# A change to a kernel

A Trainium2 kernel in raw Bass. Each change is traced through the code before it is run; then its result is given, and at the end why.

## The inputs

From the reference program:

~~~python
D_MODEL = 1024
BATCH = 1
SEQ = 256
DEPTH = 2
GRID_W = 64
CTX_LEN = 256
HEAD_DIM = D_MODEL // 16
N_ATT_HEADS = 6
N_ATT_KV = 2
N_NA_HEADS = 4
N_RET_HEADS = 6
ATT_Q = N_ATT_HEADS * HEAD_DIM
ATT_KV = N_ATT_KV * HEAD_DIM
NA_W = N_NA_HEADS * HEAD_DIM
RET_W = N_RET_HEADS * HEAD_DIM
MIX_W = ATT_Q + NA_W + RET_W
IN_COLS = ATT_Q + 2 * ATT_KV + 3 * NA_W + 4 * RET_W
Q_BLOCK = 128
NA_WIN_ROWS = 8
NA_WIN_COLS = 16
RET_CHUNK = 128
ROPE_THETA = 10000.0
N_EXPERTS = 16
N_EXPERT_GROUPS = 4
TOP_GROUPS = 1
TOP_K = 2
D_EXPERT = 512
EPS = 1e-6
NEG_INF = -1e30
kernel_name = 'hybrid_diffusion_trunk'
_drawn_inputs = setup_inputs
def setup_inputs(seed: int = 0) -> dict:
    key = jax.random.key(seed)
    ks = jax.random.split(key, 21)
    nrm = jax.random.normal
    f = jnp.float32
    sd = D_MODEL ** -0.5
    decay_init = jnp.log(2.0 ** (5.0 + jnp.arange(N_RET_HEADS, dtype=f)) - 1.0)
    return {
        'x': nrm(ks[0], (BATCH, SEQ, D_MODEL), f),
        'c': nrm(ks[1], (BATCH, D_MODEL), f),
        'ctx': nrm(ks[2], (BATCH, CTX_LEN, D_MODEL), f),
        'c_ctx': nrm(ks[3], (D_MODEL,), f),
        'w_ada': nrm(ks[4], (DEPTH, D_MODEL, 6 * D_MODEL), f) * (0.5 * sd),
        'b_ada': 0.02 * nrm(ks[5], (DEPTH, 6 * D_MODEL), f),
        'norm1_g': 1.0 + 0.02 * nrm(ks[6], (DEPTH, D_MODEL), f),
        'norm2_g': 1.0 + 0.02 * nrm(ks[7], (DEPTH, D_MODEL), f),
        'w_in': nrm(ks[8], (DEPTH, D_MODEL, IN_COLS), f) * sd,
        'q_norm_g': 1.0 + 0.02 * nrm(ks[9], (DEPTH, HEAD_DIM), f),
        'k_norm_g': 1.0 + 0.02 * nrm(ks[10], (DEPTH, HEAD_DIM), f),
        'na_rpb': 0.1 * nrm(ks[11], (DEPTH, N_NA_HEADS, 2 * NA_WIN_ROWS - 1, 2 * NA_WIN_COLS - 1), f),
        'ret_decay': decay_init[None, None, :] + 0.05 * nrm(ks[12], (DEPTH, 2, N_RET_HEADS), f),
        'mix_g': 1.0 + 0.02 * nrm(ks[13], (DEPTH, MIX_W), f),
        'w_out': nrm(ks[14], (DEPTH, MIX_W, D_MODEL), f) * MIX_W ** -0.5,
        'w_router': nrm(ks[15], (D_MODEL, N_EXPERTS), f) * sd,
        'b_router': 0.01 * nrm(ks[16], (N_EXPERTS,), f),
        'w_exp1': nrm(ks[17], (DEPTH, N_EXPERTS, D_MODEL, D_EXPERT), f) * sd,
        'w_exp3': nrm(ks[18], (DEPTH, N_EXPERTS, D_MODEL, D_EXPERT), f) * sd,
        'w_exp2': nrm(ks[19], (DEPTH, N_EXPERTS, D_EXPERT, D_MODEL), f) * D_EXPERT ** -0.5,
        'final_g': 1.0 + 0.02 * nrm(ks[20], (D_MODEL,), f),
    }
def setup_inputs(seed=0):
    import zlib
    import numpy as np
    out = dict(_drawn_inputs(seed))
    spreads = {}
    factors = {'q_norm_g': 8.0, 'k_norm_g': 8.0, 'na_rpb': 2.988, 'mix_g': 2.745, 'final_g': 2.939}
    for name, (base, spread) in spreads.items():
        noise = np.random.default_rng([zlib.crc32(name.encode()), seed]).standard_normal(out[name].shape)
        drawn = base * np.exp(spread * noise) if base else spread * noise
        out[name] = __import__('jax').numpy.asarray(drawn.astype(out[name].dtype))
    for name, factor in factors.items():
        out[name] = (out[name] * factor).astype(out[name].dtype)
    return out
~~~

## The kernel

This version passes the check below. Parts that the changes do not touch are left out, as marked.

~~~python
from contextlib import ExitStack
import numpy as np
import concourse.bass as bass
from concourse import mybir
F32 = mybir.dt.float32
F32R = mybir.dt.float32r
I32 = mybir.dt.int32
U32 = mybir.dt.uint32
ALU = mybir.AluOpType
ACT = mybir.ActivationFunctionType
X_AXIS = mybir.AxisListType.X
P = 128
D = 1024
DEPTH = 2
KD = D // P
SEQ = 256
CTX = 256
NT = (SEQ + CTX) // P
LT = SEQ // P
HD = 64
GRID_W = 64
IN_COLS = 2944
# ... lines 23 to 27 left out
HALF = 512
# ... lines 29 to 31 left out
N_Q, N_K, N_V = 640, 896, 1152
R_Q, R_K, R_V, R_G = 1408, 1792, 2176, 2560
# ... lines 34 to 39 stand in the diff
ADA_RET = range(6, 12)
ADA_MERGE = [range(12, 14), range(21, 22)]
ADA_ROUTE = [range(14, 16), range(22, 23)]
ADA_SLOTS = [range(16, 20), range(23, 24)]
ADA_COMBINE = range(20, 21)
_ada_first = [0] * (DEPTH * N_ADA)
WIN0, WOUT0, MOE0 = [0] * DEPTH, [0] * DEPTH, [0] * DEPTH
STREAM = [("ada", ADA_START), ("ada", ADA_NORM), ("win", 0), ("ada", ADA_RET), ("ada", ADA_MERGE[0]), ("wout", 0),
          ("ada", ADA_ROUTE[0]), ("ada", ADA_SLOTS[0]), ("moe", 0), ("ada", ADA_COMBINE), ("win", 1),
          ("ada", ADA_MERGE[1]), ("wout", 1), ("ada", ADA_ROUTE[1]), ("ada", ADA_SLOTS[1]), ("moe", 1)]
_b = 0
for _kind, _what in STREAM:
    if _kind == "ada":
        for _job in _what:
            _ada_first[_job] = _b
# ... lines 55 to 66 stand in the diff
    width = win_cols(n)
    if t < q_tiles(l):
        return [(0, width)]
    out = []
    for a, b in ((A_K, N_Q), (N_K, R_Q), (R_K, R_G)):
        a, b = max(a - n * HALF, 0), min(b - n * HALF, width)
# ... lines 73 to 81 stand in the diff
    for _what, _count in (("norm1", NT), ("merge", q_tiles(_l)), ("norm2", q_tiles(_l))):
        ROWS_BEFORE[_l, _what] = _n
        _n += _count
PAIRS = {
    "A": [(A_Q + 128 * i, True) for i in range(3)] + [(A_K, False)],
# ... lines 87 to 104 left out
UNITS = [units(l) for l in range(DEPTH)]
UNITS_BEFORE = [0, len(UNITS[0])]
# ... lines 107 to 113 left out
SCORE_BANK = [0, 1, 6]
# ... lines 115 to 155 left out
def trunk(nc, g, out):
    mod_d = nc.dram_tensor("mod_scratch", [DEPTH, 2, 6 * D], F32).ap()
    rpb_d = nc.dram_tensor("rpb_scratch", [DEPTH * 4 * 15, 128], F32).ap()
    near_d = nc.dram_tensor("bias_scratch", [DEPTH * 4 * 15, GRID_W, GRID_W], F32).ap()
    h2_d = [nc.dram_tensor(f"h2_scratch{l}", [q_tiles(l) * P, D], F32).ap() for l in range(DEPTH)]
    slot_d = [nc.dram_tensor(f"slot_token_scratch{l}", [P * SLOT_T[l], 1], U32).ap() for l in range(DEPTH)]
    y_d = [nc.dram_tensor(f"y_scratch{l}", [P * SLOT_T[l], D], F32).ap() for l in range(DEPTH)]
    with ExitStack() as ctx:
        def sb(name, shape, dt=F32):
            return ctx.enter_context(nc.sbuf_tensor("sb_" + name, shape, dt))
        def sem(name):
            return ctx.enter_context(nc.semaphore(name))
# ... lines 168 to 183 stand in the diff
        c_col = sb("c_col", [P, KD, 2])
        w_rt = sb("w_router", [P, KD, N_EXP])
        b_rt = sb("b_router", [P, N_EXP])
        qk_gain = sb("qk_gain", [P, DEPTH, 2, HD])
        lg = sb("log_decay", [P, 4, 2 * DEPTH * N_RH])
        lgt = sb("log_decay_tmp", [P, 2, 2 * DEPTH * N_RH])
        cols = sb("norm_cols", [P, 5, KD])
# ... lines 191 to 201 left out
        rowbuf = R2
# ... lines 203 to 210 left out
        ps = ctx.enter_context(nc.psum_tensor("ps", [P, 8, HALF], F32))
        w_full = [sem(f"w_full{i}") for i in range(RING)]
        w_used = sem("w_used")
        in_c, in_x, in_tables, in_const, in_decay = sem("in_c"), sem("in_x"), sem("in_tables"), sem("in_const"), sem("in_decay")
        in_rpb, rpb_out, bias_spread = sem("in_rpb"), sem("rpb_out"), sem("bias_spread")
        in_brow = [sem(f"in_brow{i}") for i in range(2)]
        mod_out = [sem(f"mod_out{i}") for i in range(2)]
        in_brow_first, mod_out_first = sem("in_brow_first"), sem("mod_out_first")
        in_cols, cols_ready = sem("in_cols"), sem("cols_ready")
        in_rows, in_mix, in_gate, in_bias = sem("in_rows"), sem("in_mix"), sem("in_gate"), sem("in_bias")
# ... lines 221 to 225 left out
        ov_w_in = [sem(f"ov_w_in{l}") for l in range(DEPTH)]
        ov_xg_in = [sem(f"ov_xg_in{l}") for l in range(DEPTH)]
        ov_y_out = [sem(f"ov_y_out{l}") for l in range(DEPTH)]
        fin_in, res_out = sem("fin_in"), sem("res_out")
        dve_step, act_step = sem("dve_step"), sem("act_step")
        pad_zero, eps_set = sem("pad_zero"), sem("eps_set")
        silu_c, decay_u, decay_ready = sem("silu_c"), sem("decay_u"), sem("decay_ready")
# ... lines 233 to 238 stand in the diff
        pair_mm, pair_act, pair_dve = sem("pair_mm"), sem("pair_act"), sem("pair_dve")
        score_mm, max_ready, probs_ready = sem("score_mm"), sem("max_ready"), sem("probs_ready")
# ... lines 241 to 251 left out
        ov_pe = [sem(f"ov_pe{l}") for l in range(DEPTH)]
        ov_act = [sem(f"ov_act{l}") for l in range(DEPTH)]
# ... lines 254 to 260 stand in the diff
            return R3[0:2, 1, (job % 2) * HALF:(job % 2 + 1) * HALF]
        def row_uses(job):
            return (job - N_FIRST) // 2 + 1
# ... lines 264 to 267 left out
        xg = [Z[:, 1024 * i:1024 * (i + 1)] for i in range(2)]
        xgT = [Z[:, 2048 + 1024 * i:3072 + 1024 * i].rearrange("p (k t) -> p k t", k=KD) for i in range(2)]
        s1 = Z[:, 4096:4608]
        act_sb = Z[:, 4608:5120]
# ... lines 272 to 277 stand in the diff
            eng.wait_ge(slots_ready, l + 1)
            n_ov = eng.value_load(ovinfo[0:1, 0:1], min_val=0, max_val=OV_MAX[0])
# ... lines 280 to 289 left out
        def _(sp):
            def load(b, dst, src):
                if b >= RING:
                    sp.wait_ge(w_used, b - RING + 1)
                sp.dma_start(dst, src).then_inc(full(b)[0], 16)
# ... lines 295 to 305 left out
            sp.dma_start(c_raw[:, 0, :], g["c"].rearrange("o (p k) -> p (o k)", k=KD)).then_inc(in_c, 16)
            sp.dma_start(c_raw[:, 1, :], g["c_ctx"].rearrange("(p k) -> p k", k=KD)).then_inc(in_c, 16)
            ada(ADA_START)
            ada(ADA_NORM)
            for l in range(DEPTH):
                for n in range(N_WIN):
                    if l == 0 and n == 0:
# ... lines 313 to 319 stand in the diff
                    ada(ADA_RET)
                ada(ADA_MERGE[l])
                for n in range(N_WOUT):
                    b = WOUT0[l] + n
                    load(b, slot(b).rearrange("p (k c) -> p k c", k=KD),
                         g["w_out"][l].rearrange("(p k) c -> p k c", k=KD)[:, :, n * HALF:(n + 1) * HALF])
# ... lines 326 to 329 left out
                def turn(e, b0, off):
                    for m, src in enumerate((w13(g["w_exp1"], l, e), w2(l, e - 1), w13(g["w_exp3"], l, e))):
                        b = b0 + m
                        sp.wait_ge(w_used, off + b - RING + 1)
                        sp.dma_start(slot(b), src).then_inc(full(b)[0], 16)
# ... lines 335 to 342 left out
                def ov_tile(t, n_ov):
                    eid = sp.value_load(ovinfo[0:1, 1 + t:2 + t], min_val=0, max_val=N_EXP - 1)
                    for m, src in enumerate((w13(g["w_exp1"], l, eid), w13(g["w_exp3"], l, eid), w2(l, eid))):
                        sp.dma_start(ring[:, m, :], src).then_inc(ov_w_in[l], 16)
                    sp.wait_ge(ov_pe[l], 4 * t + 4)
                    sp.nop()
                overflow(sp, l, ov_tile, lambda: sp.wait_ge(w_used, MOE0[l] + N_MOE))
# ... lines 350 to 352 left out
        def _(pe):
            mm, tp = nc.tensor.matmul, nc.tensor.transpose
            def ada(jobs, bank0=0):
                for job in jobs:
# ... lines 357 to 359 left out
                    pe.wait_ge(*full(b))
# ... lines 361 to 363 left out
                    last.then_inc(w_used, 1)
            def rows_transposed(n):
                pe.wait_ge(row_ready, n + 1)
                if n >= 2:
                    pe.wait_ge(rowT_act, n - 1)
                    pe.wait_ge(rowT_dve, n - 1)
                src = rowbuf[:, n % 2, :].rearrange("p (c k) -> p k c", k=KD)
                for half in range(2):
                    for q in range(4):
                        last = tp(ps[:, 2 + 2 * (n % 2) + half, q * P:(q + 1) * P], src[:, 4 * half + q, :], ident)
                    last.then_inc(rowT_mm, 1)
            def projection(l):
                first = ROWS_BEFORE[l, "norm1"]
# ... lines 377 to 402 stand in the diff
                    if job >= 4:
# ... lines 404 to 411 left out
            def attention(l):
                us, before = UNITS[l], UNITS_BEFORE[l]
                def scores(i):
# ... lines 415 to 417 left out
                    bank = ps[:, SCORE_BANK[n % 3], :]
# ... lines 419 to 531 left out
            def moe(l):
# ... lines 533 to 560 left out
                def y(e, i):
# ... lines 562 to 566 left out
                    for k in range(KF):
                        for half in range(2):
# ... lines 569 to 571 left out
                            w_hi, w_lo = w2_hi[:, k % 2, cols], w2_lo[:, k % 2, cols]
# ... lines 573 to 632 left out
            for l in range(DEPTH):
# ... lines 634 to 662 left out
                pe.sem_inc(w_used, N_WOUT)
# ... lines 664 to 676 left out
        NORMS_BEFORE = {(0, "norm1"): 0, (0, "norm2"): NT, (1, "norm1"): NT + q_tiles(0),
                        (1, "norm2"): 2 * NT + q_tiles(0), "final": 2 * NT + q_tiles(0) + q_tiles(1)}
# ... lines 679 to 682 left out
        def _(act):
            A = nc.scalar.activation
            step = [0]
            def square_sqrt(x, dst, k):
                A(dst, x, ACT.Square, accum_out=ss[:, k:k + 1]).then_inc(row_sq, 1)
                act.wait_ge(row_sq, k + 1)
                A(rstd[:, k:k + 1], ss[:, k:k + 1], ACT.Sqrt, bias=eps[:], scale=1.0 / D).then_inc(row_std, 1)
            def norm_stat(l, what, t):
                n, k = ROWS_BEFORE[l, what] + t, NORMS_BEFORE[l, what] + t
                if what == "norm2":
                    act.wait_ge(x_upd, 2 * (NT * l + t + 1))
                elif l:
# ... lines 695 to 700 stand in the diff
            def rows_moved(n, t):
                act.wait_ge(rowT_mm, 2 * n + 1)
                A(T[:, 0:4, t * P:(t + 1) * P], ps[:, 2 + 2 * (n % 2), :].rearrange("p (k c) -> p k c", k=4),
                  ACT.Copy).then_inc(rowT_act, 1)
# ... lines 705 to 715 stand in the diff
                    rows_moved(n + t, t)
                    if t + 2 < count:
                        norm_stat(l, what, t + 2)
            def attention(l):
                us, before = UNITS[l], UNITS_BEFORE[l]
                def exponentials(i):
                    n, cols = before + i, P * len(us[i]["keys"])
# ... lines 723 to 729 left out
                def transposed_moved(i):
# ... lines 731 to 734 left out
                    A(R2[:, 1, (n % 2) * HALF:(n % 2) * HALF + cols], ps[:, 2 + n % 2, 0:cols],
                      ACT.Copy).then_inc(pT_ev, 1)
# ... lines 737 to 741 left out
            def retention(l):
                lag, ahead = const("lag"), const("ahead")
                def decays(r):
# ... lines 745 to 749 left out
                    A(near, ahead, ACT.Exp, scale=lg[:, 0, f:f + 1]).then_inc(decay_exp, 1)
                    A(far, lag, ACT.Exp, bias=lg[:, 2, f:f + 1], scale=lg[:, 0, f:f + 1]).then_inc(decay_exp, 1)
                    if r:
                        act.wait_ge(w_ready, head)
                    A(T[:, 6, 0:LAGS], behind, ACT.Exp, scale=lg[:, 1, b:b + 1]).then_inc(decay_exp, 1)
                    A(T[:, 7, 0:LAGS], lag, ACT.Exp, bias=lg[:, 2, b:b + 1], scale=lg[:, 1, b:b + 1]).then_inc(decay_exp, 1)
                def moved(r):
                    head, nq = l * N_RH + r, q_tiles(l)
                    act.wait_ge(ro_mm, head + 1)
                    A(z[:, 0:nq, R_Q + HD * r:R_Q + HD * (r + 1)],
                      ps[:, 7 - 2 * (head % 2), 0:nq * HD].rearrange("p (t d) -> p t d", d=HD),
                      ACT.Copy).then_inc(ro_ev, 1)
# ... lines 762 to 772 left out
            def moe(l):
# ... lines 774 to 827 left out
            def ov_tile(l):
                def tile(t, _):
                    act.wait_ge(ov_pe[l], 4 * t + 1)
                    A(xgT[0], ps[:, 4:6, :].rearrange("p b (k c) -> p (b k) c", k=4), ACT.Copy).then_inc(ov_act[l], 1)
                    act.wait_ge(ov_pe[l], 4 * t + 2)
                    A(s1, ps[:, 0, :], ACT.Silu).then_inc(ov_act[l], 1)
                    act.wait_ge(ov_pe[l], 4 * t + 3)
                    A(ov_actT, ps[:, 6, :].rearrange("p (k c) -> p k c", k=KF), ACT.Copy).then_inc(ov_act[l], 1)
                    act.wait_ge(ov_pe[l], 4 * t + 4)
                    A(ybuf[0].rearrange("p (b c) -> p b c", b=2), ps[:, 2:4, :], ACT.Copy).then_inc(ov_act[l], 1)
                return tile
            def combine(l, tiles):
                for t in tiles:
                    act.wait_ge(yg_in[t], 32 * (l + 1))
                    A(yg[t][:, 0, :], yg[t][:, 0, :], ACT.Copy, scale=rw[:, t, 0:1]).then_inc(comb_mul, 1)
# ... lines 843 to 848 left out
            A(c_col[:].rearrange("p k s -> p s k"), c_raw[:], ACT.Silu).then_inc(silu_c, 1)
            act.wait_ge(decay_u, 1)
            A(lgt[:, 0, :], lgt[:, 0, :], ACT.Exp, scale=-1.0).then_inc(decay_u, 1)
            act.wait_ge(in_x, 16 * NT)
            act.wait_ge(eps_set, 1)
            for l in range(DEPTH):
# ... lines 855 to 857 left out
                norm_stat(l, "norm1", 0)
                norm_stat(l, "norm1", 1)
# ... lines 860 to 862 left out
                norm_stat(l, "norm1", 2)
                cols_moved(l, 1)
                if l:
                    combine(0, (3,))
                norm_stat(l, "norm1", 3)
                cols_moved(l, 2)
# ... lines 869 to 884 stand in the diff
                        job = l * N_PAIRS + PAIR_FIRST[group] + i
                        if job % 2 == 0:
                            cols = P * (nq if is_q else NT)
                            act.wait_ge(pair_mm, job + 1)
                            A(T[:, PAIR_SLOT[group] + i, 0:cols], ps[:, 2 + job % 4, 0:cols], ACT.Copy,
# ... lines 890 to 904 left out
                for t in range(nq):
# ... lines 906 to 908 left out
                    A(hr[:, t, :], hss[:, t, :], ACT.Sqrt, bias=eps[:], scale=1.0 / HD).then_inc(mg_std, 1)
# ... lines 910 to 915 left out
                A(rtmp[:, 0:nq * N_EXP], rtmp[:, 0:nq * N_EXP], ACT.Exp).then_inc(rt_exp, 1)
# ... lines 917 to 924 left out
        def _(dve):
            V = nc.vector
            step = [0]
            def link(ins):
                step[0] += 1
                ins.then_inc(dve_step, 1)
                dve.wait_ge(dve_step, step[0])
            def tt(o, a, b, op):
                return V.tensor_tensor(o, a, b, op)
# ... lines 934 to 940 left out
            def norm_row(l, what, t):
# ... lines 942 to 946 left out
                tt(rowbuf[:, n % 2, :], rowbuf[:, n % 2, :], rows[2 * s + 1], ALU.add).then_inc(row_ready, 1)
# ... lines 948 to 954 left out
            def scaled_row(l, t):
                n, k = ROWS_BEFORE[l, "norm1"] + t, NORMS_BEFORE[l, "norm1"] + t
                dve.wait_ge(row_std, k + 1)
                link(V.reciprocal(rstd[:, k:k + 1], rstd[:, k:k + 1]))
                V.tensor_scalar(rowbuf[:, n % 2, :], X[:, t, :], rstd[:, k:k + 1], None, ALU.mult).then_inc(row_ready, 1)
# ... lines 960 to 969 stand in the diff
                              ps[:, 3 + 2 * (n % 2), :].rearrange("p (k c) -> p k c", k=4)).then_inc(rowT_dve, 1)
            def ada_moved(jobs, bank0=0):
                for job in jobs:
                    if job < N_FIRST:
                        dve.wait_ge(in_brow_first, 16)
                    else:
                        dve.wait_ge(in_brow[job % 2], 16 * row_uses(job))
                    dve.wait_ge(w_used, ADA_BLOCK[job] + 1)
# ... lines 978 to 1006 left out
                dve.wait_ge(qk_ready, NT * l + t + 1)
# ... lines 1008 to 1016 stand in the diff
                            qk_squares(l, tile)
                    if i == first[3]:
                        dve.wait_ge(qk_std, l + 1)
                        link(V.reciprocal(hr[:, :, 0:8], hr[:, :, 0:8]))
                        for tile in range(LT):
                            qk_norm(l, tile)
                    if i == first[4]:
                        for tile in range(LT, NT):
                            qk_norm(l, tile)
# ... lines 1026 to 1032 stand in the diff
                v = R3[:].rearrange("p a b -> p (a b)").rearrange("p (n k) -> p n k", k=GRID_W)
                tt(v, v, const("mask").unsqueeze(1).to_broadcast([P, 32, GRID_W]), ALU.add).then_inc(bias_ready, 1)
            def pairs_moved(l, group):
                for i, (_, is_q) in enumerate(PAIRS[group]):
# ... lines 1037 to 1045 left out
            def attention(l):
                us, before = UNITS[l], UNITS_BEFORE[l]
# ... lines 1048 to 1065 left out
            def retention(l):
# ... lines 1067 to 1078 left out
                def weighted(r):
                    for j, (_, _, table) in enumerate(jobs):
                        job = RJ_BEFORE[l] + r * nj + j
                        dve.wait_ge(rscore_mm, job + 1)
                        before = r * nj + j - 4
                        if before >= 0:
                            dve.wait_ge(ro_mm, l * N_RH + before // nj + 1)
# ... lines 1086 to 1102 left out
            def merge_row(l, t):
                n = ROWS_BEFORE[l, "merge"] + t
                row = rowbuf[:, n % 2, :]
# ... lines 1106 to 1121 left out
            def routing(l):
# ... lines 1123 to 1166 left out
                chosen, _ = first_of_max(hi1, 4, const("down")[:, 0:4])
# ... lines 1168 to 1221 left out
            def moe(l):
# ... lines 1223 to 1227 left out
                def gated(e, i):
                    n = l * N_EXP + e
                    dve.wait_ge(w_used, i * RING + (moe_block(l, e, 1) + 1))
# ... lines 1231 to 1234 left out
                def y_moved(e, i):
                    n = l * N_EXP + e
                    dve.wait_ge(w_used, i * RING + (moe_block(l, e, 2) + 1))
                    if n >= 2:
                        dve.wait_ge(y_out[e % 2], i * 16 + 16 * (n // 2))
                    V.tensor_copy(ybuf[e % 2][:, HALF:], ps[:, 3, :]).then_inc(y_dve, 1)
                def w2_rests(e, i):
                    n, b = l * N_EXP + e, moe_block(l, e, 2)
                    for u in range(2 * KF):
                        at = slice(u % 2 * HALF, (u % 2 + 1) * HALF)
                        dve.wait_ge(w2_rounded, i * 4 * KF + (2 * KF * n + u + 1))
                        tt(w2_lo[:, u % 4 // 2, at], ring[:, b % RING, u * HALF:(u + 1) * HALF],
                           w2_hi[:, u % 4 // 2, at].bitcast(F32), ALU.subtract).then_inc(w2_split, 1)
                def actT_rest(e, i):
                    n = l * N_EXP + e
                    dve.wait_ge(aT_hi, i * 2 + (n + 1))
                    tt(actT_lo[:, e % 2, :, :].rearrange("p k c -> p (k c)"), ps[:, 6, :],
                       actT_hi[:, e % 2, :, :].rearrange("p k c -> p (k c)").bitcast(F32), ALU.subtract).then_inc(aT_ev, 1)
# ... lines 1253 to 1276 left out
            def combine(l, tiles):
                done = sum(q_tiles(m) for m in range(l))
                dve.wait_ge(in_gate, 32 * (2 * l + 2))
                for t in tiles:
# ... lines 1281 to 1289 stand in the diff
            dve.wait_ge(in_decay, 16)
            x, t0, t1, acc = lg[:, 3, :], lgt[:, 0, :], lgt[:, 1, :], lg[:, 0, :]
# ... lines 1292 to 1307 left out
            for l in range(DEPTH):
# ... lines 1309 to 1316 left out
                    dve.wait_ge(in_const, 16 * N_CONST_LOADS)
                    link(V.tensor_scalar(qk_gain[:, :, 0, :], qk_gain[:, :, 0, :], HD ** -0.5, None, ALU.mult))
# ... lines 1319 to 1324 stand in the diff
                    scaled_row(l, 1)
                for t in range(NT):
                    cols_moved(l, t)
                    if t + 2 < NT:
                        if l:
# ... lines 1330 to 1335 stand in the diff
                pairs_moved(l, "N")
# ... lines 1337 to 1355 left out
                dve.wait_ge(in_gate, 32 * (2 * l + 1))
                for job in ADA_MERGE[l]:
                    dve.wait_ge(mod_out[job % 2], 16 * row_uses(job))
# ... lines 1359 to 1388 left out
        def _(pool):
            dma = pool.dma_start
            def bcast(ap, n=P):
                return ap.partition_broadcast(n)
            def brow(job):
                src = g["b_ada"][job // N_ADA, (job % N_ADA) * HALF:(job % N_ADA + 1) * HALF]
                dma(modrow(job), bcast(src, 2)).then_inc(in_brow[job % 2], 16)
            def modulation_out(jobs):
                for job in jobs:
                    pool.wait_ge(ada_ev, job + 1)
                    l, n = job // N_ADA, job % N_ADA
                    dma(mod_d[l, :, n * HALF:(n + 1) * HALF], modrow(job)).then_inc(mod_out[job % 2], 16)
                    pool.wait_ge(mod_out[job % 2], 16 * row_uses(job))
                    if any(first <= job and job + 2 < end for first, end in ADA_RUNS):
                        brow(job + 2)
            def norm_cols(l):
                def column(v):
                    return v.rearrange("(p k) -> p k", k=KD)
                for s in range(2):
                    dma(cols[:, 2 * s, :], column(mod_d[l, s, D:2 * D])).then_inc(in_cols, 16)
                    dma(cols[:, 2 * s + 1, :], column(mod_d[l, s, 0:D])).then_inc(in_cols, 16)
                dma(cols[:, 4, :], column(g["norm1_g"][l])).then_inc(in_cols, 16)
            def norm_rows(l, streams):
                for s in range(streams):
                    dma(rows[2 * s], bcast(mod_d[l, s, 4 * D:5 * D])).then_inc(in_rows, 16)
                    dma(rows[2 * s + 1], bcast(mod_d[l, s, 3 * D:4 * D])).then_inc(in_rows, 16)
# ... lines 1415 to 1421 stand in the diff
                    for r in range(2):
                        for h in range(4):
                            row = (l * 4 + h) * 15 + 7 - (2 * t + r)
                            dma(v[r * GRID_W:(r + 1) * GRID_W, h, t],
                                near_d[row:row + 4].rearrange("k q c -> q k c")).then_inc(in_bias, 16)
            dma(Z[0:2, 0:N_FIRST * HALF], bcast(g["b_ada"][0, 0:N_FIRST * HALF], 2)).then_inc(in_brow_first, 16)
            dma(ids[:], g["ids"]).then_inc(in_const, 16)
            dma(w_rt[:], g["w_router"].rearrange("(p k) e -> p k e", k=KD)).then_inc(in_const, 16)
            dma(b_rt[:], bcast(g["b_router"])).then_inc(in_const, 16)
# ... lines 1431 to 1436 stand in the diff
                dma(mod_d[0, :, a:b], Z[0:2, a:b]).then_inc(mod_out_first, 16)
                pool.wait_ge(mod_out_first, 16 if jobs == ADA_START else 32)
# ... lines 1439 to 1448 stand in the diff
            pool.wait_ge(rpb_out, 16)
            for l in range(DEPTH):
                src = bass.AP(rpb_d.tensor, l * 60 * P + 63, [[P, 60], [-1, GRID_W], [1, GRID_W]])
                dma(near_d[l * 60:(l + 1) * 60], src).then_inc(bias_spread, 16)
# ... lines 1453 to 1458 stand in the diff
                pool.wait_ge(score_mm, UNITS_BEFORE[l] + len(UNITS[l]))
                for job in ADA_MERGE[1] if l else ADA_RET[0:2]:
                    brow(job)
                dma(R3[:, 0, :], bcast(g["mix_g"][l])).then_inc(in_mix, 16)
# ... lines 1463 to 1468 left out
                norm_rows(l, nq // LT)
                for t in range(nq):
                    n = ROWS_BEFORE[l, "norm2"] + t
                    pool.wait_ge(row_ready, n + 1)
# ... lines 1473 to 1480 stand in the diff
                modulation_out(ADA_ROUTE[l])
                pool.wait_ge(slots_ready, l + 1)
# ... lines 1483 to 1489 left out
                dma(slot_tok[:, 0:SLOT_T[l]], slot_d[l].rearrange("(p n) o -> p (n o)", n=SLOT_T[l])).then_inc(slot_in, 16)
# ... lines 1491 to 1496 left out
                def y_store(e):
# ... lines 1498 to 1500 left out
                    dma(y_rows[:, e, :], ybuf[e % 2]).then_inc(y_out[e % 2], 16)
                gather(0, xg[0], xg_in[0])
                gather(1, xg[1], xg_in[1])
# ... lines 1504 to 1511 stand in the diff
                        gather(e, xg[e % 2], xg_in[e % 2])
# ... lines 1513 to 1518 left out
                pool.wait_ge(y_zero, 16 * sum(OV_MAX[:l + 1]))
                def ov_tile(t, _):
                    gather(N_EXP + t, xg[0], ov_xg_in[l])
                    pool.wait_ge(ov_act[l], 4 * t + 4)
                    dma(y_rows[:, N_EXP + t, :], ybuf[0]).then_inc(ov_y_out[l], 16)
# ... lines 1524 to 1533 left out
                else:
                    dma(R3[:, 0, :], bcast(g["final_g"])).then_inc(fin_in, 16)
            for t in range(LT):
                pool.wait_ge(fin_ready, t + 1)
                dma(out[0, t * P:(t + 1) * P], rowbuf[:, t, :]).then_inc(res_out, 16)
            pool.wait_ge(res_out, 16 * LT)
# ... lines 1540 to 1555 left out
~~~

## The check

Each version is built for the chip and then run in the instruction-level simulator with its race detector on. The run must end, and the outputs must be finite and agree with the reference within bounds. A version can fail by a data race, a semaphore race, a deadlock, NaN or inf, wrong values, a read of memory that it has not written, or a refusal by the build. The simulator fills memory that was never written with NaN and refuses most reads of bytes that still belong to an earlier tile.

## Change 1, to the kernel above

~~~diff
--- before.py
+++ after.py
@@ -34,6 +34,7 @@
 OV_MAX = [7, 3]
 SLOT_T = [N_EXP + n for n in OV_MAX]
 RING = 6
+WIN_UNITS = 4
 N_ADA, N_WIN, N_WOUT, N_MOE = 12, 6, 2, 3 * N_EXP
 ADA_START = range(0, 4)
 ADA_NORM = range(4, 6)
@@ -55,12 +56,16 @@
             _b += 1
     else:
         {"win": WIN0, "wout": WOUT0, "moe": MOE0}[_kind][_what] = _b
-        _b += {"win": N_WIN, "wout": N_WOUT, "moe": N_MOE}[_kind]
+        _b += {"win": N_WIN + 1, "wout": N_WOUT, "moe": N_MOE}[_kind]
+HOLES = [w + N_WIN - 1 for w in WIN0]
+assert all(h % RING == RING - 1 for h in HOLES)
 ADA_BLOCK = tuple(_ada_first)
 N_FIRST = 6
 ADA_RUNS = ((6, 14), (14, 21), (21, 22), (22, 24))
 def q_tiles(l):
     return NT if l < DEPTH - 1 else LT
+def win_block(l, n):
+    return WIN0[l] + n + (n == N_WIN - 1)
 def win_cols(n):
     return min(HALF, IN_COLS - n * HALF)
 def needed(l, t, n):
@@ -73,9 +78,11 @@
         if a < b:
             out.append((a, b))
     return out
-PROJ = [[(n, t) for n in range(N_WIN) for t in range(NT) if needed(l, t, n)] for l in range(DEPTH)]
+PASSES = [(0, (0, 1)), (0, (2, 3))] + [(n, (0, 1, 2, 3)) for n in range(1, N_WIN)]
+PROJ = [[(n, t) for n, tiles in PASSES for t in tiles if needed(l, t, n)] for l in range(DEPTH)]
 PROJ_BEFORE = [0, len(PROJ[0])]
-PROJ_BANKS = [6, 7, 0, 1]
+def proj_bank(n, t):
+    return (6, 7, 0, 1)[t] if n % 2 == 0 else 2 + t
 ROWS_BEFORE = {}
 _n = 0
 for _l in range(DEPTH):
@@ -168,16 +175,24 @@
         X = sb("x", [P, NT, D])
         with nc.sbuf_tensor("sb_transposed", [P, 8, NT * P], F32) as T:
             pass
+        with nc.sbuf_tensor("sb_h_hi", [P, KD, NT * P], F32R) as h_hi:
+            pass
         w2_hi = sb("w2_hi", [P, 2, D], F32R)
         w2_lo = sb("w2_lo", [P, 2, D], F32R)
         Z = sb("z", [P, NT * IN_COLS])
-        ring = sb("ring", [P, RING, 4096])
+        with nc.sbuf_tensor("sb_ring", [P, RING, 4096], F32) as ring:
+            pass
+        sb("ring_head", [P, RING - 1, 4096])
+        win_hi = sb("win_hi", [P, WIN_UNITS, HALF], F32R)
+        win_lo = sb("win_lo", [P, WIN_UNITS, HALF], F32R)
+        with nc.sbuf_tensor("sb_h_lo", [P, KD, NT * P], F32R) as h_lo:
+            pass
         R1 = sb("r1", [P, 2, 1024])
+        R3 = sb("r3", [P, 2, 1024])
         with nc.sbuf_tensor("sb_r2", [P, 2, 1024], F32) as R2:
             pass
         actT_hi = sb("actT_hi", [P, 2, KF, P], F32R)
         actT_lo = sb("actT_lo", [P, 2, KF, P], F32R)
-        R3 = sb("r3", [P, 2, 1024])
         C = sb("constants", [P, N_CONST])
         ids = sb("ids", [P, SLOT_T[0] + NT], U32)
         c_raw = sb("c_raw", [P, 2, KD])
@@ -233,6 +248,8 @@
         ada_mm, ada_ev = sem("ada_mm"), sem("ada_ev")
         row_sq, row_std, row_ready = sem("row_sq"), sem("row_std"), sem("row_ready")
         rowT_mm, rowT_act, rowT_dve = sem("rowT_mm"), sem("rowT_act"), sem("rowT_dve")
+        h_round, h_split = sem("h_round"), sem("h_split")
+        win_rounded, win_split, win_free = sem("win_rounded"), sem("win_split"), sem("win_free")
         proj_mm, proj_act, proj_dve = sem("proj_mm"), sem("proj_act"), sem("proj_dve")
         qk_ss, qk_std, qk_ready = sem("qk_ss"), sem("qk_std"), sem("qk_ready")
         bias_ready, na_done = sem("bias_ready"), sem("na_done")
@@ -254,7 +271,9 @@
         ov_dve = [sem(f"ov_dve{l}") for l in range(DEPTH)]
         comb_mul, moe_x, fin_ready = sem("comb_mul"), sem("moe_x"), sem("fin_ready")
         def full(b):
-            return w_full[b % RING], 16 * (b // RING + 1)
+            skipped = sum(h < b and h % RING == b % RING for h in HOLES)
+            return w_full[b % RING], 16 * (b // RING + 1 - skipped)
+        rpb_pad = Z[0:120, 4096:4096 + P]
         def modrow(job):
             if job < N_FIRST:
                 return Z[0:2, job * HALF:(job + 1) * HALF]
@@ -272,6 +291,7 @@
         ov_actT = Z[:, 5120:5632].rearrange("p (k t) -> p k t", k=KF)
         ybuf = [Z[:, 6144 + 1024 * i:7168 + 1024 * i] for i in range(2)]
         yg = [Z[:, 2048 * i:2048 * (i + 1)].rearrange("p (k c) -> p k c", k=2) for i in range(NT)]
+        moe_gate = [Z[:, NT * IN_COLS - D * (2 - s):NT * IN_COLS - D * (1 - s)] for s in range(2)]
         rtmp = Z[:, 8192:8192 + 30 * 64 + 64]
         rows = [Z[:, 1024 * i:1024 * (i + 1)] for i in range(5)]
         def overflow(eng, l, tile, ready):
@@ -313,7 +333,7 @@
                         sp.wait_ge(in_cols, 16 * 5)
                     if l and n == 1:
                         sp.wait_ge(yg_in[NT - 1], 32)
-                    b, c = WIN0[l] + n, win_cols(n)
+                    b, c = win_block(l, n), win_cols(n)
                     load(b, slot(b)[:, 0:KD * c].rearrange("p (k c) -> p k c", k=KD),
                          g["w_in"][l].rearrange("(p k) c -> p k c", k=KD)[:, :, n * HALF:n * HALF + c])
                 if l == 0:
@@ -377,26 +397,36 @@
                 rows_transposed(first)
                 rows_transposed(first + 1)
                 pe.wait_ge(ada_ev, (ADA_COMBINE if l else ADA_NORM)[-1] + 1)
-                for i, (n, t) in enumerate(PROJ[l]):
-                    job, b = PROJ_BEFORE[l] + i, WIN0[l] + n
-                    if i < NT:
-                        pe.wait_ge(rowT_act, first + t + 1)
-                        pe.wait_ge(rowT_dve, first + t + 1)
-                    if job >= 4:
-                        pe.wait_ge(proj_act if job % 2 == 0 else proj_dve, (job - 4) // 2 + 1)
-                    pe.wait_ge(*full(b))
-                    w = ring[:, b % RING, 0:KD * win_cols(n)].rearrange("p (k c) -> p k c", k=KD)
-                    bank = ps[:, PROJ_BANKS[job % 4], :]
-                    for lo, hi in needed(l, t, n):
-                        for k in range(KD):
-                            last = mm(bank[:, lo:hi], T[:, k, t * P:(t + 1) * P], w[:, k, lo:hi],
-                                      start=(k == 0), stop=(k == KD - 1))
-                    last.then_inc(proj_mm, 1)
-                    if i in (1, 2):
-                        rows_transposed(first + i + 1)
-                    if i + 1 == len(PROJ[l]) or PROJ[l][i + 1][0] != n:
-                        pe.wait_ge(proj_mm, job + 1)
-                        pe.sem_inc(w_used, 1)
+                job = PROJ_BEFORE[l]
+                for i, (n, tiles) in enumerate(PASSES):
+                    tiles = [t for t in tiles if needed(l, t, n)]
+                    pe.wait_ge(h_split, NT * l + tiles[-1] + 1)
+                    if n >= 2:
+                        before = PROJ_BEFORE[l] + sum(m < n - 1 for m, _ in PROJ[l])
+                        pe.wait_ge(proj_act, (before + 1) // 2)
+                        pe.wait_ge(proj_dve, before // 2)
+                    for k in range(KD):
+                        u = (len(PASSES) * l + i) * KD + k
+                        pe.wait_ge(win_split, u + 1)
+                        w_hi, w_lo = win_hi[:, u % WIN_UNITS, :], win_lo[:, u % WIN_UNITS, :]
+                        for t in tiles:
+                            x_hi, x_lo = h_hi[:, k, t * P:(t + 1) * P], h_lo[:, k, t * P:(t + 1) * P]
+                            for lo, hi in needed(l, t, n):
+                                o = ps[:, proj_bank(n, t), lo:hi]
+                                mm(o, x_hi, w_hi[:, lo:hi], start=(k == 0), stop=False)
+                                mm(o, x_hi, w_lo[:, lo:hi], start=False, stop=False)
+                                last = mm(o, x_lo, w_hi[:, lo:hi], start=False, stop=(k == KD - 1))
+                            if k == KD - 1:
+                                last.then_inc(proj_mm, 1)
+                                job += 1
+                        if k < KD - 1:
+                            last.then_inc(win_free, 1)
+                    if i == 0:
+                        rows_transposed(first + 2)
+                        rows_transposed(first + 3)
+                    else:
+                        pe.wait_ge(proj_mm, job)
+                        pe.sem_inc(w_used, 2 if n == N_WIN - 1 else 1)
             def pairs(l, group):
                 for i, (c0, is_q) in enumerate(PAIRS[group]):
                     job = l * N_PAIRS + PAIR_FIRST[group] + i
@@ -695,6 +725,8 @@
                     act.wait_ge(moe_x, sum(q_tiles(m) for m in range(l - 1)) + t + 1)
                 if n >= 2:
                     act.wait_ge(rowT_mm, 2 * (n - 1))
+                if what == "norm1" and t >= 2:
+                    act.wait_ge(h_split, NT * l + t - 1)
                 if h2_stored(n, n % 2):
                     act.wait_ge(h2_out[n % 2], h2_stored(n, n % 2))
                 square_sqrt(X[:, t, :], rowbuf[:, n % 2, :], k)
@@ -705,11 +737,30 @@
             def cols_moved(l, t):
                 n, s = ROWS_BEFORE[l, "norm1"] + t, 2 * (t // LT)
                 act.wait_ge(cols_ready, l + 1)
-                act.wait_ge(rowT_mm, 2 * n + 1)
+                act.wait_ge(rowT_mm, 2 * n + 2)
+                row = rowbuf[:, n % 2, :].rearrange("p (k c) -> p k c", k=KD)
                 for k in range(4):
-                    last = A(T[:, k, t * P:(t + 1) * P], ps[:, 2 + 2 * (n % 2), k * P:(k + 1) * P], ACT.Identity,
+                    last = A(row[:, k, :], ps[:, 2 + 2 * (n % 2), k * P:(k + 1) * P], ACT.Identity,
                              bias=cols[:, s + 1, k:k + 1], scale=cols[:, s, k:k + 1])
                 last.then_inc(rowT_act, 1)
+                act.wait_ge(rowT_act, n + 1)
+                act.wait_ge(rowT_dve, n + 1)
+                A(h_hi[:, :, t * P:(t + 1) * P], row, ACT.Copy).then_inc(h_round, 1)
+            def win_rounds(l, i):
+                n = PASSES[i][0]
+                b, c = win_block(l, n), win_cols(n)
+                act.wait_ge(*full(b))
+                for k in range(KD):
+                    u = (len(PASSES) * l + i) * KD + k
+                    p, kk = (u - WIN_UNITS) // KD, (u - WIN_UNITS) % KD
+                    if p >= len(PASSES) * l:
+                        if kk < KD - 1:
+                            act.wait_ge(win_free, p * (KD - 1) + kk + 1)
+                        else:
+                            done = sum(len([t for t in tiles if needed(l, t, m)])
+                                       for m, tiles in PASSES[:p - len(PASSES) * l + 1])
+                            act.wait_ge(proj_mm, PROJ_BEFORE[l] + done)
+                    A(win_hi[:, u % WIN_UNITS, 0:c], ring[:, b % RING, k * c:(k + 1) * c], ACT.Copy).then_inc(win_rounded, 1)
             def norm(l, what, count):
                 n = ROWS_BEFORE[l, what]
                 for t in range(count):
@@ -869,16 +920,23 @@
                 cols_moved(l, 3)
                 if l == 0:
                     act.wait_ge(mod_out_first, 32)
+                    act.wait_ge(rpb_out, 16)
+                act.wait_ge(w_used, win_block(l, 0))
+                win_rounds(l, 0)
+                win_rounds(l, 1)
+                win_rounds(l, 2)
                 std_after = next(i for i, (n, _) in enumerate(PROJ[l]) if n == 2)
                 for i, (n, t) in enumerate(PROJ[l]):
                     job = PROJ_BEFORE[l] + i
+                    if 1 <= n < N_WIN - 1 and PROJ[l][i - 1][0] != n:
+                        win_rounds(l, n + 2)
                     if i == std_after:
                         act.wait_ge(qk_ss, NT * (l + 1))
                         A(hr[:, :, 0:8], hss[:, :, 0:8], ACT.Sqrt, bias=eps[:], scale=1.0 / HD).then_inc(qk_std, 1)
                     if job % 2 == 0:
                         act.wait_ge(proj_mm, job + 1)
                         for lo, hi in needed(l, t, n):
-                            last = A(z[:, t, n * HALF + lo:n * HALF + hi], ps[:, PROJ_BANKS[job % 4], lo:hi], ACT.Copy)
+                            last = A(z[:, t, n * HALF + lo:n * HALF + hi], ps[:, proj_bank(n, t), lo:hi], ACT.Copy)
                         last.then_inc(proj_act, 1)
                 def pairs_moved(group):
                     for i, (_, is_q) in enumerate(PAIRS[group]):
@@ -960,10 +1018,22 @@
             def cols_moved(l, t):
                 n, s = ROWS_BEFORE[l, "norm1"] + t, 2 * (t // LT)
                 dve.wait_ge(rowT_mm, 2 * n + 2)
+                row = rowbuf[:, n % 2, :].rearrange("p (k c) -> p k c", k=KD)
                 for k in range(4):
-                    last = V.tensor_scalar(T[:, 4 + k, t * P:(t + 1) * P], ps[:, 3 + 2 * (n % 2), k * P:(k + 1) * P],
+                    last = V.tensor_scalar(row[:, 4 + k, :], ps[:, 3 + 2 * (n % 2), k * P:(k + 1) * P],
                                            cols[:, s, 4 + k:5 + k], cols[:, s + 1, 4 + k:5 + k], ALU.mult, ALU.add)
                 last.then_inc(rowT_dve, 1)
+                dve.wait_ge(h_round, NT * l + t + 1)
+                tt(h_lo[:, :, t * P:(t + 1) * P], row, h_hi[:, :, t * P:(t + 1) * P].bitcast(F32),
+                   ALU.subtract).then_inc(h_split, 1)
+            def win_rests(l, i):
+                n = PASSES[i][0]
+                b, c = win_block(l, n), win_cols(n)
+                for k in range(KD):
+                    u = (len(PASSES) * l + i) * KD + k
+                    dve.wait_ge(win_rounded, u + 1)
+                    tt(win_lo[:, u % WIN_UNITS, 0:c], ring[:, b % RING, k * c:(k + 1) * c],
+                       win_hi[:, u % WIN_UNITS, 0:c].bitcast(F32), ALU.subtract).then_inc(win_split, 1)
             def rows_moved(n, t):
                 dve.wait_ge(rowT_mm, 2 * n + 2)
                 V.tensor_copy(T[:, 4:8, t * P:(t + 1) * P],
@@ -1008,9 +1078,14 @@
             def projection(l):
                 if l == 0:
                     dve.wait_ge(mod_out_first, 32)
+                    dve.wait_ge(rpb_out, 16)
+                for i in range(3):
+                    win_rests(l, i)
                 first = {n: next(i for i, (m, _) in enumerate(PROJ[l]) if m == n) for n in range(N_WIN)}
                 for i, (n, t) in enumerate(PROJ[l]):
                     job = PROJ_BEFORE[l] + i
+                    if 1 <= n < N_WIN - 1 and i == first[n]:
+                        win_rests(l, n + 2)
                     if i == first[2]:
                         dve.wait_ge(proj_act, (PROJ_BEFORE[l] + first[1] + 1) // 2)
                         for tile in range(NT):
@@ -1026,7 +1101,7 @@
                     if job % 2 == 1:
                         dve.wait_ge(proj_mm, job + 1)
                         for lo, hi in needed(l, t, n):
-                            last = V.tensor_copy(z[:, t, n * HALF + lo:n * HALF + hi], ps[:, PROJ_BANKS[job % 4], lo:hi])
+                            last = V.tensor_copy(z[:, t, n * HALF + lo:n * HALF + hi], ps[:, proj_bank(n, t), lo:hi])
                         last.then_inc(proj_dve, 1)
             def bias(l):
                 dve.wait_ge(in_bias, 16 * 16 * (l + 1))
@@ -1281,9 +1356,9 @@
                     dve.wait_ge(comb_mul, done + t + 1)
                     y0, y1 = yg[t][:, 0, :], yg[t][:, 1, :]
                     link(V.scalar_tensor_tensor(out=y0, in0=y1, scalar=rw[:, t, 1:2], in1=y0, op0=ALU.mult, op1=ALU.add))
-                    link(tt(y0, y0, R1[:, t // LT, :], ALU.mult))
+                    link(tt(y0, y0, moe_gate[t // LT], ALU.mult))
                     tt(X[:, t, :], X[:, t, :], y0, ALU.add).then_inc(moe_x, 1)
-            V.memset(R3[0:120, 0, 0:P], 0.0).then_inc(pad_zero, 1)
+            V.memset(rpb_pad, 0.0).then_inc(pad_zero, 1)
             V.memset(hss[:], 1.0).then_inc(pad_zero, 1)
             V.memset(eps[:], EPS).then_inc(eps_set, 1)
             nl = 2 * DEPTH * N_RH
@@ -1319,6 +1394,7 @@
                 else:
                     combine(0, (0,))
                     ada_moved(ADA_COMBINE)
+                    dve.wait_ge(mod_out[ADA_COMBINE[-1] % 2], 16 * row_uses(ADA_COMBINE[-1]))
                     norm_cols(1)
                     combine(0, (1,))
                     scaled_row(l, 0)
@@ -1330,6 +1406,7 @@
                             combine(0, (t + 2,))
                         scaled_row(l, t + 2)
                 projection(l)
+                dve.wait_ge(proj_mm, PROJ_BEFORE[l] + len(PROJ[l]))
                 bias(l)
                 V.tensor_scalar(behind, const("lag"), 0.0, None, ALU.min).then_inc(behind_ready, 1)
                 pairs_moved(l, "A")
@@ -1415,7 +1492,7 @@
                 dma(rows[4], bcast(g["norm2_g"][l])).then_inc(in_rows, 16)
             def gates(l, k):
                 for s in range(2):
-                    dma(R1[:, s, :], bcast(mod_d[l, s, (3 * k + 2) * D:(3 * k + 3) * D])).then_inc(in_gate, 16)
+                    dma(moe_gate[s] if k else R1[:, s, :], bcast(mod_d[l, s, (3 * k + 2) * D:(3 * k + 3) * D])).then_inc(in_gate, 16)
             def bias(l):
                 v = R3[:].rearrange("p a b -> p (a b)").rearrange("p (h t k c) -> p h t k c", h=4, t=2, c=GRID_W)
                 for t in range(2):
@@ -1431,6 +1508,10 @@
             for l in range(DEPTH):
                 dma(qk_gain[:, l, 0, :], bcast(g["q_norm_g"][l])).then_inc(in_const, 16)
                 dma(qk_gain[:, l, 1, :], bcast(g["k_norm_g"][l])).then_inc(in_const, 16)
+            pool.wait_ge(pad_zero, 1)
+            dma(rpb_pad[:, 48:79], g["na_rpb"].rearrange("l h r c -> (l h r) c")).then_inc(in_rpb, 16)
+            pool.wait_ge(in_rpb, 16)
+            dma(rpb_d, rpb_pad).then_inc(rpb_out, 16)
             for jobs in (ADA_START, ADA_NORM):
                 a, b = jobs[0] * HALF, (jobs[-1] + 1) * HALF
                 pool.wait_ge(ada_ev, jobs[-1] + 1)
@@ -1439,10 +1520,6 @@
                 if jobs == ADA_START:
                     norm_cols(0)
             pool.wait_ge(row_ready, NT)
-            pool.wait_ge(pad_zero, 1)
-            dma(R3[0:120, 0, 48:79], g["na_rpb"].rearrange("l h r c -> (l h r) c")).then_inc(in_rpb, 16)
-            pool.wait_ge(in_rpb, 16)
-            dma(rpb_d, R3[0:120, 0, 0:P]).then_inc(rpb_out, 16)
             pool.wait_ge(in_const, 16 * N_CONST_LOADS)
             for l in range(DEPTH):
                 dma(slot_d[l].rearrange("(p n) o -> p (n o)", n=SLOT_T[l]), ids[:, 0:SLOT_T[l]]).then_inc(slot_zero, 16)
@@ -1453,6 +1530,7 @@
             for l in range(DEPTH):
                 nq = q_tiles(l)
                 pool.wait_ge(bias_spread, 32)
+                pool.wait_ge(proj_mm, PROJ_BEFORE[l] + len(PROJ[l]))
                 bias(l)
                 for t in range(OV_MAX[l]):
                     dma(y_d[l].rearrange("(p n) d -> p n d", n=SLOT_T[l])[:, N_EXP + t, :], g["zeros"]).then_inc(y_zero, 16)
@@ -1473,8 +1551,6 @@
                     dma(h2_d[l][t * P:(t + 1) * P], rowbuf[:, n % 2, :]).then_inc(h2_out[n % 2], 16)
                 for job in (ADA_ROUTE[0] if l == 0 else range(22, 24)):
                     brow(job)
-                if l == 0:
-                    gates(0, 1)
                 pool.wait_ge(rt_mm, l + 1)
                 for i in range(2):
                     pool.wait_ge(h2_out[i], h2_stored(ROWS_BEFORE[l, "norm2"] + nq, i))
@@ -1504,8 +1580,7 @@
                 modulation_out(ADA_SLOTS[l][2:])
                 if l == 0:
                     norm_cols(1)
-                else:
-                    gates(1, 1)
+                gates(l, 1)
                 for e in range(N_EXP):
                     if e >= 2:
                         pool.wait_ge(xT_mm, 2 * (l * N_EXP + e - 1))
~~~

### Trace

1. The diff in order.
   - Constants: `WIN_UNITS = 4`. A win group takes 7 block numbers, one of them a hole. `win_block`, `PASSES` and `proj_bank` are new, and `PROJ` is now built over `PASSES`.
   - SBUF: `h_hi` shares T's bytes. `win_hi`/`win_lo` share ring slot 5. `h_lo` shares R1 and R3, with R3 moved next to R1.
   - Semaphores: `h_round`, `h_split`, `win_rounded`, `win_split`, `win_free`. `full` subtracts holes.
   - `rpb_pad` is in Z at 4096 and `moe_gate` is in Z's tail.
   - SP: `win_block` in the loads.
   - PE: the projection becomes three F32R products per k, over passes, waiting on `h_split` and `win_split`.
   - ACT: an extra wait in `norm_stat`, `cols_moved` into rowbuf plus rounding, `win_rounds`, and new waits before the projection.
   - DVE: the same for `cols_moved` plus the split, `win_rests`, a wait on `mod_out`, and a wait on `proj_mm` before bias.
   - Pool: the rpb traffic moves earlier, bias waits for `proj_mm`, and the moe gates load after the slots.

2. Does the build-time assertion hold? The stream counts 4+2 blocks, so `WIN0[0]` = 6 and the hole is 11, with 11 % 6 = 5. After 7 blocks comes 13. RET takes 6 (19), `ADA_MERGE[0]` is range(12,14) (21), wout takes 2 (23), route 2 (25), slots 4 (29), moe 48 (77) and combine 1 (78). `WIN0[1]` = 78, its hole is 83, and 83 % 6 = 5. The assertion holds.

3. Do the ring counts agree? Slot 5 receives block 5, skips 11, then receives 17. `full(17)` gives 16*(2+1-1) = 32, which is the second load. `w_used` rises once for each of blocks 6 to 10 and by 2 for 11 and 12. That makes 7 increments, and block 17's load waits for 12, reached only after the last pass. ACT waits `w_used` >= 6 before it writes `win_hi`, so block 5 has been consumed. Closed.

4. Space. The ring was 98304 bytes per partition. `ring_head` is 81920, and `win_hi` and `win_lo` are 8192 each, again 98304. `h_lo` is 16384, exactly R1 plus R3. `h_hi` is 16384, exactly `w2_hi` plus `w2_lo`. Nothing grows. The F32R tensors follow the form of `w2_hi`: ACT writes the rounded copy and DVE subtracts its F32 bitcast. TensorE writes only to PSUM here, and its SBUF operands are reads.

5. The row buffer. `cols_moved` now writes into `rowbuf[:, n % 2, :]`, which the transposes read. Both engines wait `rowT_mm` >= 2n+2, so both half-row transposes are complete. ACT waits `rowT_act` and `rowT_dve` >= n+1 before rounding, and DVE subtracts after `h_round`. For t = 2, `norm_stat` waits `h_split` >= NT*l + 1, which is tile 0's split, before its Square overwrites that row. That access is ordered.

6. Does PE reach its second pair of transposes? The first trip is l = 0, first = 0. PE transposes rows 0 and 1, so `rowT_mm` is 4. It waits for `ada_ev` and enters pass i = 0, tiles (0, 1). `pe.wait_ge(h_split, NT * l + tiles[-1] + 1)` asks for 2. DVE runs `cols_moved(0, 0)`, `scaled_row(0, 2)`, `cols_moved(0, 1)` and `scaled_row(0, 3)`, and ACT supplies the stats and roundings between them, so `h_split` reaches 2. That wait is met.

7. Next in pass 0, at k = 0: u = 0 and `pe.wait_ge(win_split, u + 1)` asks for 1. The only increment of `win_split` is in `win_rests`, a new DVE function. Its calls are `for i in range(3): win_rests(l, i)` at the head of DVE's `projection(l)`, and `win_rests(l, n + 2)` inside that same function. It is a new name, so every call stands in the diff.

8. Where is DVE when PE asks for it? Its main loop reads `for t in range(NT): cols_moved(l, t)` followed by `projection(l)`. At t = 2, `dve.wait_ge(rowT_mm, 2 * n + 2)` with n = 2 asks for 6. `rowT_mm` is 4. Rows 2 and 3 are transposed only by PE's `if i == 0: rows_transposed(first + 2)` and the line after it, which stand after the whole k loop of pass 0. The removed code had `if i in (1, 2): rows_transposed(first + i + 1)` and needed only a DMA'd weight block before it, not work from DVE.

9. Could another source break this ring of waits? ACT is the upstream of `win_rests`: `win_rounds(l, 0)` sits after `cols_moved(l, 3)`, and ACT's `cols_moved(l, 2)` itself waits `rowT_mm` >= 6. So ACT stops at the same place, and `win_rounded` also stays 0. `rowT_mm` is incremented only in `rows_transposed` among the printed lines. PE's instruction stream is in order, and a blocked wait on it lets no later transpose go. The cycle is: PE pass 0 waits for `win_split` 1; DVE gives it only after `cols_moved(0, 2)`; that needs `rowT_mm` 6; PE gives it only after pass 0.

10. Could unseen lines call the transposes earlier? Lines of PE between `first = ROWS_BEFORE` and the loop are printed in the hunk: `rows_transposed(first)`, `rows_transposed(first + 1)`, then the `ada_ev` wait. An earlier transposition of row 2 would also double the `rowT_mm` count. Closed against that escape.

11. The remaining places, briefly. Pass 1 would use banks 0 and 1, and n = 1 would use banks 2 to 5 after `h_split` 4, so the transposes' banks are evacuated. `rpb_pad` lies in z's tile 1, and both evacuating engines wait `rpb_out` 16. In layer 1, `modrow(20)` is R3's second half. DVE waits `mod_out[0]` >= 16*8, matching jobs 6 to 20 even, before `h_lo` overwrites it. `moe_gate` covers Z 9728 to 11776 and overlaps `rtmp` up to 10176, but its load follows the `slots_ready` wait. Whether the qk scratch lies in R1 is in left-out lines. None of these is reached before step 9's stop, apart from the early rpb traffic, which is ordered by `pad_zero` and `in_rpb`.

12. Weighing: the cycle does not depend on timing or data, and it is met in the first projection of layer 0, before any wrong value could reach an output. The other suspicions closed or rest on unseen lines. The forecast is a deadlock: PE, ACT and DVE stop, and SP and Pool stop behind them.

Verdict before the run: it deadlocks (chance of passing: 2 in 100).

### Result

The version deadlocked.

~~~text
DeadlockException: Deadlock detected!
simulate(): machine quiescent with 54 timeline(s) still parked — deadlock:
  core 0 I-5245: parked on SemWait { wait: SyncWait { sync_type: semaphore, id: 161, ant_name: Some("rowT_mm"), wait_mode: sem_ge_imm, wait_value: Some(6), wait_reg: None }, receive_overhead_ns: 8 }
  core 0 I-631: parked on SemWait { wait: SyncWait { sync_type: semaphore, id: 167, ant_name: Some("win_split"), wait_mode: sem_ge_imm, wait_value: Some(1), wait_reg: None }, receive_overhead_ns: 29 }
[cut]
~~~

## Trying a fix

Steps 7 to 9 found it: the parked waits are `rowT_mm` 6, which `cols_moved(0, 2)` asks for, and PE's `win_split` 1. The message is cut after these two. PE must transpose rows 2 and 3 before pass 0.

~~~diff
--- before.py
+++ after.py
@@ -398,4 +398,6 @@
                 rows_transposed(first + 1)
                 pe.wait_ge(ada_ev, (ADA_COMBINE if l else ADA_NORM)[-1] + 1)
+                rows_transposed(first + 2)
+                rows_transposed(first + 3)
                 job = PROJ_BEFORE[l]
                 for i, (n, tiles) in enumerate(PASSES):
@@ -422,8 +424,5 @@
                         if k < KD - 1:
                             last.then_inc(win_free, 1)
-                    if i == 0:
-                        rows_transposed(first + 2)
-                        rows_transposed(first + 3)
-                    else:
+                    if i:
                         pe.wait_ge(proj_mm, job)
                         pe.sem_inc(w_used, 2 if n == N_WIN - 1 else 1)
~~~

Rows 2 and 3 need only evacuations and `scaled_row`, none of which waits for a pass, so `rowT_mm` reaches 8 and both engines reach the weight splits. Counts and space do not change, and pass n = 1 still waits for `h_split` 4 before banks 2 to 5. The main risk is a hidden second fault: left-out qk scratch may lie in R1 under the live `h_lo`, or layer 1 may reuse bytes too early. Chance of passing: 72 in 100.

The patched version stopped with an error in the simulator.

~~~text
RuntimeError: I-3398: start=True matmul into ps clears the has_written bits of its PSUM bank on partitions 0-127 while an accumulation group is still open there (no stop=True yet): that group's next start=False matmul would overwrite its partial sums instead of accumulating
~~~

### A second try, on top of the first

The first deadlock is gone; a fault it hid now shows. The message says that a `start=True` matmul I-3398 into `ps` clears a bank where a group is still open. For t of 2 or 3 in layer 1, `needed(1, t, 1)` gives two ranges, columns 0 to 128 and 384 to 512, both in bank 2 + t. The removed loop ran all k of one range before the next. The change put `for k in range(KD)` outside `for lo, hi in needed(l, t, n)`, so at k = 0 the second range's `start=(k == 0)` clears the first group's bits. A repair needs one group per bank. A matmul over the span from the first `lo` to the last `hi` gives that without relying on leftover bits; every other printed pass has at most one range per tile.

~~~diff
--- before.py
+++ after.py
@@ -414,9 +414,9 @@
                         for t in tiles:
                             x_hi, x_lo = h_hi[:, k, t * P:(t + 1) * P], h_lo[:, k, t * P:(t + 1) * P]
-                            for lo, hi in needed(l, t, n):
-                                o = ps[:, proj_bank(n, t), lo:hi]
-                                mm(o, x_hi, w_hi[:, lo:hi], start=(k == 0), stop=False)
-                                mm(o, x_hi, w_lo[:, lo:hi], start=False, stop=False)
-                                last = mm(o, x_lo, w_hi[:, lo:hi], start=False, stop=(k == KD - 1))
+                            lo, hi = needed(l, t, n)[0][0], needed(l, t, n)[-1][1]
+                            o = ps[:, proj_bank(n, t), lo:hi]
+                            mm(o, x_hi, w_hi[:, lo:hi], start=(k == 0), stop=False)
+                            mm(o, x_hi, w_lo[:, lo:hi], start=False, stop=False)
+                            last = mm(o, x_lo, w_hi[:, lo:hi], start=False, stop=(k == KD - 1))
                             if k == KD - 1:
                                 last.then_inc(proj_mm, 1)
~~~

Each tile now keeps one group open in its own bank, so no start clears another group. The span stays within 512 columns, the extra weight columns are rounded and split by `win_rounds` and `win_rests`, and the evacuations still copy only the needed ranges. Counts do not move. Remaining risks are reuse of bytes in layer 1 and left-out scratch under `h_lo`, or values out of bounds at the end. Chance of passing: 82 in 100.

The patched version passed the check.

The run confirms that both faults are gone; each try removed one. The first also makes pass 0 wait for rows 2 and 3, so the early start is lost; `PASSES` still splits n = 0. "PE must transpose rows 2 and 3 before pass 0" is therefore too strict: calling `win_rounds(l, 0)` and `win_rests(l, 0)` before `cols_moved(l, 2)` on their engines would also break this cycle. The span also computes columns 128 to 384. "A repair needs one group per bank" is too strict: disjoint ranges may share a bank if only the first matmul sets `start` and only the last sets `stop`. The patched version was not run on a chip.

## Why change 1 failed

In-order engines that wait on each other's semaphores need some order in which every wait can be met; the code shows this. A chip would hang too, as the Trainium skill's hang debugging page lists unsatisfiable waits. For the second fault its PSUM page rules: `first_mm` clears the whole bank's bits, and a later product overwrites there, with wrong numbers and no error on a chip. The removed loop's inner k kept groups apart.

The trace in hindsight. The forecast of a deadlock was right, and steps 7 to 9 decided it. Step 8 is false in "needed only a DMA'd weight block before it, not work from DVE": the removed loop also waited `rowT_act` and `rowT_dve` at `first + t + 1`, so 1 and 2 in layer 0 before it transposed row 2. DVE reaches those before its third tile. Step 12's "The other suspicions closed or rest on unseen lines" skips a fault it never raised, the two interleaved `start` groups in one bank in layer 1. Step 11 leaves the qk scratch to left-out lines; the patched version leaves that scratch alone and passed.

To carry over. When a matmul loop gains operands prepared by other engines, check that their producers do not first wait for work the same PE queue issues after that loop. When k moves outermost, check that no two column ranges with their own `start` share a bank on the same 32-partition quadrant while both groups are open.
